# A change to a kernel

A Trainium2 kernel in Tile. Each change is traced through the code before it is run; then its result is given, and at the end why.

## The inputs

From the reference program:

~~~python
D_MODEL = 1024
BATCH = 1
SEQ = 512
DEPTH = 1
EPS = 1e-6
D_FF = 2816
MLA_HEADS = 8
MLA_Q_RANK = 384
MLA_KV_RANK = 256
MLA_NOPE = 64
MLA_ROPE = 32
MLA_V = 64
MLA_THETA = 10000.0
MLA_WIDTH = MLA_HEADS * MLA_V
DIL_HEADS = 8
DIL_HEAD_DIM = 64
DIL_PATTERNS = ((128, 1), (512, 4), (2048, 16))
DIL_WIDTH = DIL_HEADS * DIL_HEAD_DIM
ROPE_THETA = 500000.0
ROPE_DIM = DIL_HEAD_DIM // 4
N_BRANCH = 2
Q_BLOCK = 128
NEG = -1e30
IN_SPLITS = (MLA_Q_RANK, MLA_KV_RANK, MLA_ROPE, DIL_WIDTH, DIL_WIDTH, DIL_WIDTH, N_BRANCH * D_MODEL)
IN_DIM = int(sum(IN_SPLITS))
DEPTH_2 = 2
CHUNK = 64
N_MIXERS = 2
N_LAYERS_A = (DEPTH_2 + N_MIXERS - 1) // N_MIXERS
N_LAYERS_B = DEPTH_2 // N_MIXERS
CONV_A_WIDTH = 31
CONV_B_WIDTH = 3
N_GROUPS = 4
EXPERTS_PER_GROUP = 8
N_EXPERTS = N_GROUPS * EXPERTS_PER_GROUP
TOP_K = 2
D_EXPERT = D_MODEL // 2
ROUTE_BLOCK = 128
ALPHA = (2.0 * DEPTH_2) ** 0.25
BETA = (8.0 * DEPTH_2) ** -0.25
LN_EPS = 1e-5
_drawn_inputs = setup_inputs
def setup_inputs(seed=0):
    out = dict(first_inputs(seed))
    for name, value in second_inputs(seed + 1).items():
        if name != "x":
            out[name + "_2"] = value
    return out
def setup_inputs(seed=0):
    import zlib
    import numpy as np
    out = dict(_drawn_inputs(seed))
    spreads = {}
    factors = {'a_b_in_2': 8.0,
     'a_b_dw_2': 8.0,
     'a_ln_g_2': 8.0,
     'a_ln_b_2': 8.0,
     'a_b_out_2': 4.026,
     'ffn_ln_g_2': 2.944,
     'ffn_ln_b_2': 3.198,
     'r_b_group_2': 4.534,
     'r_b_expert_2': 5.727}
    for name, (base, spread) in spreads.items():
        noise = np.random.default_rng([zlib.crc32(name.encode()), seed]).standard_normal(out[name].shape)
        drawn = base * np.exp(spread * noise) if base else spread * noise
        out[name] = __import__('jax').numpy.asarray(drawn.astype(out[name].dtype))
    for name, factor in factors.items():
        out[name] = (out[name] * factor).astype(out[name].dtype)
    return out
~~~

## The kernel

This version passes the check below. Parts that the changes do not touch are left out, as marked.

~~~python
import math
from contextlib import ExitStack
import numpy as np
import concourse.bass as bass
import concourse.tile as tile
from concourse import mybir
from concourse.bass import ds
from concourse._compat import with_exitstack
F32 = mybir.dt.float32
F32R = mybir.dt.float32r
BF = mybir.dt.bfloat16
I32 = mybir.dt.int32
# ... lines 13 to 16 left out
P = 128
T = 512
D = 1024
DC = 8
DFF = 2816
EPS = 1e-6
# ... lines 23 to 25 left out
NSLAB = 22
# ... lines 27 to 42 left out
def layout(inp):
    r = {}
    def tiles(w, order=None, width=256):
# ... lines 46 to 52 left out
    taps = np.zeros((32, D), np.float32)
    taps[:31] = inp["a_w_dw_2"][0]
    taps = taps.reshape(8, 4, 8, 4, 32).transpose(1, 4, 2, 0, 3).reshape(P, 256)
# ... lines 56 to 77 left out
    r["a_in"], r["a_out"] = tiles(inp["a_w_in_2"][0]), tiles(inp["a_w_out_2"][0])
# ... lines 79 to 153 left out
    def job(self, fn, alloc=(), free=(), blocks=(), pieces=(), splits=None):
        self.jobs.append(dict(fn=fn, alloc=list(alloc), free=list(free), blocks=list(blocks), pieces=list(pieces)))
        return len(self.jobs) - 1
# ... lines 157 to 160 left out
        for j, job in enumerate(self.jobs):
# ... lines 162 to 170 left out
        for job in self.jobs:
# ... lines 172 to 174 left out
        for j, job in enumerate(self.jobs):
# ... lines 176 to 207 left out
def body(ctx, tc, A, out, stop=99, dbg=None):
    nc = tc.nc
    vec, act, pe, pool, sp = nc.vector, nc.scalar, nc.tensor, nc.gpsimd, nc.sync
    drv = Drv(NSLAB)
    S = {}
    cp = ctx.enter_context(tc.tile_pool(name="cp", bufs=1))
    slab = ctx.enter_context(tc.tile_pool(name="slab", bufs=NSLAB))
    wk = ctx.enter_context(tc.tile_pool(name="wk", bufs=9))
# ... lines 216 to 222 left out
    def w_(dt=F32, shape=(P, T)):
        return wk.tile(list(shape), dt, name=nm("w"), tag="w")
    def s_(n=16, dt=F32):
        return sm.tile([P, n], dt, name=nm("s"), tag="s")
    def mm_():
        return mmp.tile([P, T], F32, name=nm("mm"), tag="mm")
    def ax_():
        return axp.tile([P, T], F32, name=nm("ax"), tag="ax")
# ... lines 231 to 233 left out
        S[name] = slab.tile(list(shape), dt, name=nm(name), tag="slab")
# ... lines 235 to 250 left out
    def piece(name, src, kc, ncols=256):
        return dict(name=name, src=src, n=kc * ncols, pat="p (k n) -> p k n", dim=dict(k=kc))
    def blk(p, kc, c0, fn=None):
        return dict(piece=p, kc=kc, c0=c0, fn=fn)
    def run():
        print("slab peak without loads", drv.plan()[0])
        for job in drv.jobs:
# ... lines 258 to 266 left out
    def gemm(blocks, xh, xl, psums, mid=None):
# ... lines 268 to 282 left out
    onesf = cp.tile([P, P], F32, name="onesf")
# ... lines 284 to 292 left out
    def col(name, j):
        o = VOFF[name] + j
        return cols[:, o : o + 1]
    def mod(l, j, one=False):
        return (mods1 if one else mods)[:, l, j : j + 1]
    LNS = (("mix_ln_g_2", "mix_ln_b_2", 0, 0, 24), ("ffn_ln_g_2", "ffn_ln_b_2", 0, 1, 0), ("mix_ln_g_2", "mix_ln_b_2", 1, 1, 24))
    def mod_cols():
        flush()
        vec.tensor_tensor(gb, mods1[:, 0, 16:24], cols[:, VOFF["a_b_out_2"] : VOFF["a_b_out_2"] + 8], ALU.mult)
        for i, (g, b, l, lm, base) in enumerate(LNS):
            gc = cols[:, VOFF[g] + 8 * l : VOFF[g] + 8 * l + 8]
            bc = cols[:, VOFF[b] + 8 * l : VOFF[b] + 8 * l + 8]
            sc, sh = mods1[:, lm, base + 8 : base + 16], mods[:, lm, base : base + 8]
# ... lines 306 to 325 left out
    rwt = cp.tile([P, 2, DC, 36], F32, name="rwt")
# ... lines 327 to 333 left out
    def moe_consts():
# ... lines 335 to 342 left out
        act.dma_start(rows2, bass.AP(tensor=rw.tensor, offset=rw.offset + 2 * T, ap=[[0, P], [1, P]]))
        vec.tensor_copy(trib, tri)
        vec.memset(onesb, 1.0)
        pt = ax_()
        pe.transpose(pt[:, 0:P], rows2, ident)
# ... lines 348 to 385 stand in the diff
        return q
    def H(c):
        return S[f"h{c // 4}"][:, c % 4, :]
    def XH(c):
        return S[f"xh{c // 4}"][:, c % 4, :]
    def XL(c):
        return S[f"xl{c // 4}"][:, c % 4, :]
    SH4 = (P, 4, T)
    XAL = [(f"{a}{i}", SH4, F32R) for a in ("xh", "xl") for i in (0, 1)]
    XFR = [a[0] for a in XAL]
    def prep_rms(c, g, sq):
        x = H(c)
# ... lines 398 to 408 stand in the diff
        act.dma_start(cols, A["cols"])
        xv = A["xT"].rearrange("(c p) t -> p c t", p=P)
        for i in range(4):
            sp.dma_start(S[f"h{i // 2}"][:, 2 * (i % 2) : 2 * (i % 2) + 2, :], xv[:, 2 * i : 2 * i + 2, :])
        act.dma_start(cst, A["cst"])
        vec.memset(onesf, 1.0)
        vec.memset(mhalf, -0.5)
        act.activation(cact, cols[:, VOFF["c_2"] : VOFF["c_2"] + 8], AF.Silu)
        for i, n in enumerate(("ffn1_post_g", "ffn2_post_g")):
            vec.tensor_scalar(hpost[:, 8 * i : 8 * i + 8], cols[:, VOFF[n] : VOFF[n] + 8], 0.5, None, op0=ALU.mult)
    drv.job(start, alloc=[("h0", SH4, F32), ("h1", SH4, F32)])
    late_ = []
    def flush():
        todo = late_[:]
        late_.clear()
        for f in todo:
            f()
    def ada_side(l, j, p):
        acc = w_()[:, :256]
        for k in range(DC):
# ... lines 429 to 460 left out
        vec.tensor_scalar(kk, kk, M, M, op0=ALU.add, op1=ALU.subtract)
        for cc in (C1, C2, C3):
            vec.scalar_tensor_tensor(a, kk, -cc, a, op0=ALU.mult, op1=ALU.add)
        vec.tensor_scalar(a, a, tabc(i, 1), PI_LO, op0=ALU.add, op1=ALU.min)
# ... lines 465 to 482 left out
    def ffn(tag, wg, wu, wd):
# ... lines 484 to 493 left out
        def gu_job(cs):
            bl = []
            for c in cs:
                bl += [blk(gp[c // 2], DC, (c % 2) * P), blk(up[c // 2], DC, (c % 2) * P)]
            al = []
            for c in cs:
                n, o = hid_name(c)
                if o == 0:
                    al.append((n, (P, 2, 2, T), F32R))
            pc, side, al2 = take_side()
            def fn():
                ps = [mm_() for _ in bl]
                gemm(bl, XH, XL, ps)
                flush()
                R = st["R"]
                for i, c in enumerate(cs):
                    g = w_()
                    vec.tensor_tensor(g, ps[2 * i], R, ALU.mult)
                    s = w_()
                    act.activation(s, g, AF.Silu)
                    u = w_()
                    vec.tensor_tensor(u, ps[2 * i + 1], R, ALU.mult)
                    hd = w_()
                    vec.tensor_tensor(hd, u, s, ALU.mult)
                    act.activation(HID(c, 0), hd, AF.Copy)
                    vec.tensor_tensor(HID(c, 1), hd, f32(HID(c, 0)), ALU.subtract)
                if side:
                    side()
            fr = XFR if cs[-1] == 21 else []
            drv.job(fn, alloc=al + al2, free=fr, blocks=bl, pieces=pc)
        def d_jobs(q):
# ... lines 525 to 553 stand in the diff
        gu_job([0, 1])
        for c in range(2, 6):
            gu_job([c])
        for q in range(4):
            if q < 3:
                a, b = qs[q + 1]
                gu_job([a])
                d_jobs(q)
                for c in range(a + 1, b):
                    gu_job([c])
            else:
# ... lines 565 to 583 stand in the diff
                prep_rms(c, col(gname, c), st["sq"])
        return nxt
    def dump(name):
        if dbg and name in dbg:
            def fn():
                for c in range(DC):
                    sp.dma_start(dbg[name][c * P : (c + 1) * P, :], H(c))
            drv.job(fn)
    def dump2(name, sl, n=4):
        if dbg and name in dbg:
            def fn():
                for c in range(n):
                    a = S[sl][:, c, :]
                    sp.dma_start(dbg[name][c * P : (c + 1) * P, :], a.bitcast(F32) if a.dtype != F32 else a)
            drv.job(fn)
    n1 = rms_next("ffn1_pre_g")
    def first_prep():
        for c in range(DC):
            n1(c)
        n1(None)
    drv.job(first_prep, alloc=XAL)
# ... lines 605 to 615 left out
    def tblk(arr, j, kc=DC, width=256):
        per = width // P
        p = shared((arr, j // per), lambda: piece(f"{arr}{j // per}", A[arr][j // per], kc, width))
        return blk(p, kc, (j % per) * P)
    def gjob(bl, xh, xl, evac, alloc=(), free=(), mid=False):
        def fn():
            ps = [mm_() for _ in bl]
            gemm(bl, xh, xl, ps, flush if mid else None)
            flush()
            for i, p_ in enumerate(ps):
                evac(i, p_)
        drv.job(fn, alloc=alloc, free=free, blocks=bl)
    def proj(js, evac, alloc=(), free=()):
        gjob([tblk("w_in", j) for j in js], XH, XL, evac, alloc, free)
    def to_tok(src, dst, j):
        pt = ax_()
        for t in range(4):
            pe.transpose(pt[:, t * P : (t + 1) * P], src[:, t * P : (t + 1) * P], ident)
        act.activation(dst[:, :, j * P : (j + 1) * P], pt.rearrange("p (t f) -> p t f", t=4), AF.Copy)
    def ev_low(n, c, ps):
        t = S[n][:, c, :]
        vec.tensor_tensor(t, ps, st["R"], ALU.mult)
        if c == 0:
            st[n] = Sum()
        st[n].add(square(t))
    def CQ(c, i):
        return S[f"cqs{c // 2}"][:, c % 2, i, :]
    def CK(c, i):
# ... lines 644 to 650 stand in the diff
                for c in range(nch):
                    t = w_()
                    vec.scalar_tensor_tensor(t, S[src][:, c, :], col(g, c), R, op0=ALU.mult, op1=ALU.mult)
                    act.activation(dst(c, 0), t, AF.Copy)
                    vec.tensor_tensor(dst(c, 1), t, f32(dst(c, 0)), ALU.subtract)
        late_.append(apply)
    proj([0, 1, 2, 3], lambda i, ps: ev_low(*(("cqr", i) if i < 3 else ("ckr", 0)), ps),
         alloc=[("cqr", SH4, F32), ("ckr", SH4, F32)])
    def ev_kr(i, ps):
        if i == 0:
            ev_low("ckr", 1, ps)
            late_.append(low_stats)
        else:
            t = w_()
            vec.tensor_tensor(t, S["tab"][:, 1 + i, :], st["R"], ALU.mult)
# ... lines 666 to 672 left out
    def ev_d(name, j0, sc):
        def ev(i, ps):
            q0 = w_()
            vec.scalar_tensor_tensor(q0, ps, sc, st["R"], op0=ALU.mult, op1=ALU.mult)
# ... lines 677 to 688 left out
            vec.tensor_tensor(t, ps, st["R"], ALU.mult)
# ... lines 690 to 746 left out
    def turn(i):
        for kc in range(4):
            pt = ax_()
# ... lines 750 to 756 left out
        vn, on = ("vd", "ob") if i < 8 else ("va", "oa")
# ... lines 758 to 768 left out
    drv.job(ld_mask, alloc=[("mask", SH4, F32)])
    for i in range(17):
        al, fr = [], []
# ... lines 772 to 786 left out
        def fn(i=i):
            if i < 16:
                scores(i)
            if i:
                turn(i - 1)
                if i % 2 == 0:
                    values(i - 1)
            if i >= 13:
                for c in (2 * (i - 13), 2 * (i - 13) + 1):
                    prep_rms(c, col("mix_pre_g", c), None)
        drv.job(fn, alloc=al, free=fr)
    dump2("oah", "oah")
    dump2("obh", "obh")
    YAL = [(f"{a}{i}", SH4, F32R) for a in ("yh", "yl") for i in (0, 1)]
# ... lines 801 to 808 left out
    for c in range(DC):
        def ev_g(i, ps, c=c):
            t = w_()
            vec.tensor_tensor(t, ps, st["R"], ALU.mult)
            act.activation(t, t, AF.Sigmoid, bias=col("b_gate", 8 * i + c))
            st[f"gm{i}"] = t
        gjob([tblk("w_in", 20 + c), tblk("w_in", 28 + c)], XH, XL, ev_g, alloc=YAL if c == 0 else [],
             free=XFR if c == 7 else [])
        bl = [tblk("w_ba", c, 4, 512), tblk("w_bb", c, 4, 512)]
        def fn1(c=c, bl=bl):
            ps = [mm_() for _ in range(2)]
            m = [st["gm0"], st["gm1"]]
            for i, o in enumerate(("oa", "ob")):
                gemm(bl[i : i + 1], lambda k: S[o + "h"][:, k, :], lambda k: S[o + "l"][:, k, :], ps[i : i + 1])
# ... lines 823 to 826 left out
        drv.job(fn1, blocks=bl, free=["oah", "oal", "obh", "obl"] if c == 7 else [])
    def simple_out(arr, xh, xl, evac, frees, alloc):
        for a, b in ((0, 4), (4, 6), (6, 8)):
            gjob([tblk(arr, j) for j in range(a, b)], xh, xl, lambda i, ps, a=a: evac(a + i, ps),
                 alloc=alloc if a == 0 else [], free=frees if b == 8 else [], mid=True)
    def ev_mix(c, ps):
        f = S[f"mf{c // 4}"][:, c % 4, :]
# ... lines 834 to 840 stand in the diff
    if stop <= 2:
        run()
        return
    drv.job(moe_consts)
    ffn("r", A["ffn2_g"], A["ffn2_u"], A["ffn2_d"])
    while sides:
        pc, side, al = take_side()
        drv.job(side, pieces=pc, alloc=al)
    def ada_next(c):
        if c is not None:
# ... lines 851 to 855 left out
        return
    class Stat:
        def __init__(self, on_pe=False):
            self.on_pe = on_pe
# ... lines 860 to 896 stand in the diff
            vec.tensor_scalar(m, m, 0.0, LN_EPS, op0=ALU.max, op1=ALU.add)
            r = s_(8)
            pool.tensor_tensor(r[:, 0:4], m, mhalf, op=ALU.pow)
# ... lines 900 to 911 stand in the diff
    def conv_a():
        def U(s, g):
            return S[f"ua{s}"][:, 1024:1564] if g == 0 else S[f"ub{s}"][:, 540 * (g - 1) : 540 * g]
        def W(s):
# ... lines 916 to 920 left out
        drv.job(zero, alloc=[(n, (P, w), F32) for n, w in (("ua0", 1564), ("ub0", 1620), ("ua1", 1564), ("ub1", 1620))])
        def taps(c):
            o = CWOFF + 32 * c
            pool.tensor_tensor(W(c % 2), eye32.rearrange("p (o m) -> p o m", o=1).to_broadcast([P, 32, 32]),
                               cols[:, o : o + 32].rearrange("p (i o) -> p i o", o=1).to_broadcast([P, 32, 32]), op=ALU.mult)
        def conv(c):
            s = c % 2
            ps = mm_()
            for j in range(8):
                for g in range(4):
                    pe.matmul(ps[32 * g : 32 * g + 32, :], W(s)[:, 4 * j + g, :], U(s, g)[:, 4 * j : 4 * j + T],
                              start=(j == 0), stop=(j == 7))
            o = CV(c)
            b = col("a_b_dw_2", c)
            if c == 0:
                st["ln"] = Stat()
                act.activation(o, ps, AF.Identity, bias=b)
                def first():
                    st["ln"].shift(o)
                    vec.tensor_tensor(o, o, st["ln"].sh, ALU.subtract)
                    st["ln"].add(o)
                late_.append(first)
# ... lines 943 to 976 stand in the diff
            L.rows()
            for c in range(DC):
                z = L.apply(c, CV(c))
                act.activation(z, z, AF.Silu, bias=col("a_ln_b_2", c), scale=col("a_ln_g_2", c))
                to_y(c, z)
        drv.job(ln, alloc=YAL, free=["cv0", "cv1"])
    NAT = [(f"nat{i}", (P, 2, D), F32) for i in range(2)]
    def ev_res(l):
        def nat(t):
            return S[f"nat{t // 2}"][:, t % 2, :]
        def turn_rows(hf):
            for t in range(4):
                pt = mm_()
                for c in range(4):
                    pe.transpose(pt[:, c * P : (c + 1) * P], H(4 * hf + c)[:, t * P : (t + 1) * P], ident)
                if hf:
                    st[f"nt{t}"] = pt
                else:
                    act.activation(nat(t)[:, 0:T], pt, AF.Copy)
        def router(c):
            for t in range(4):
                pe.matmul(st["pl"][:, t * 36 : (t + 1) * 36], H(c)[:, t * P : (t + 1) * P], rwt[:, l, c, :],
                          start=(c == 0 and t == 0), stop=(c == DC - 1), skip_group_check=True)
        def ev(c, ps):
            vec.scalar_tensor_tensor(H(c), ps, mod(l, 16 + c, True), H(c), op0=ALU.mult, op1=ALU.add)
            if c == 0:
                L = st["ln"] = Stat()
# ... lines 1004 to 1027 left out
    def rows_out(l):
        r = st["ln"].r
        for t in range(4):
            sc, b = r[:, t : t + 1], r[:, 4 + t : 5 + t]
# ... lines 1032 to 1035 left out
    def conv_b():
        for c in range(DC):
            bl = [tblk("b_in", 8 * i + c) for i in range(3)]
            def fn(c=c, bl=bl):
                ps = [mm_() for _ in bl]
                gemm(bl, XH, XL, ps)
                g = w_()
                act.activation(g, ps[1], AF.Copy)
                up = slab.tile([P, 2 + T], F32, name=nm("up"), tag="slab")
                vec.memset(up[:, 0:2], 0.0)
                vec.tensor_tensor(up[:, 2:], ps[2], g, ALU.mult)
                o = w_()
                vec.tensor_scalar(o, up[:, 0:T], col("b_w_dw_2", c), None, op0=ALU.mult)
                for j in (1, 2):
                    vec.scalar_tensor_tensor(o, up[:, j : j + T], col("b_w_dw_2", 8 * j + c), o, op0=ALU.mult, op1=ALU.add)
                vec.tensor_tensor(o, ps[0], o, ALU.mult)
                to_y(c, o)
            al = YAL + [("up_", SH4, F32), ("up2_", SH4, F32)] if c == 0 else []
# ... lines 1054 to 1061 left out
    def route(l, pl):
# ... lines 1063 to 1065 left out
        L = lg[:, 0:144].rearrange("p (t n) -> p t n", t=4)
# ... lines 1067 to 1081 left out
        vec.tensor_reduce(gm, G, axis=AX.X, op=ALU.max)
# ... lines 1083 to 1087 left out
        vec.tensor_scalar(w4, w4b, 0.0, BIGI, op0=ALU.is_lt, op1=ALU.mult)
# ... lines 1089 to 1091 left out
        vec.tensor_reduce(gi, W4, axis=AX.X, op=ALU.min)
        vec.tensor_tensor(W4, i4, b3(gi, 4), ALU.not_equal)
        vec.tensor_scalar(w4, w4, NEG, None, op0=ALU.mult)
        W4x = w4.rearrange("p (t n o) -> p t n o", t=4, o=1).to_broadcast([P, 4, 4, 8])
        vec.tensor_tensor(W1.rearrange("p t (g e) -> p t g e", g=4), E.rearrange("p t (g e) -> p t g e", g=4), W4x, ALU.add)
        m1, m2, e1 = s_(4), s_(4), s_(4)
# ... lines 1098 to 1127 left out
        def row(i):
            pb = ax_()
# ... lines 1130 to 1138 left out
        def rest():
            c2 = cnt.rearrange("p (a b) -> p a b", b=2)
            fl = s_(16)
            vec.tensor_tensor(fl.rearrange("p (a o) -> p a o", o=1), c2[:, :, 0:1], c2[:, :, 1:2], ALU.max)
            fi = s_(16, I32)
            vec.tensor_scalar(fi, fl, 64.0, None, op0=ALU.is_gt)
            rb["flag"] = fi
            d, e, q = s_(4), s_(4), s_(4)
            act.activation(w4c, w4b, AF.Exp)
            vec.tensor_tensor(d, m2, m1, ALU.subtract)
            act.activation(e, d, AF.Exp)
            vec.tensor_reduce(gs, w4c.rearrange("p (t n) -> p t n", t=4), axis=AX.X, op=ALU.add)
            vec.tensor_scalar(q, e, 1.0, None, op0=ALU.add)
            vec.tensor_tensor(q, q, gs, ALU.mult)
            vec.reciprocal(cw[:, 8:12], q)
            vec.tensor_tensor(cw[:, 12:16], cw[:, 8:12], e, ALU.mult)
            row(2)
            row(3)
        return rest
    def slot_index(sc):
        rw = S["rowsl"]
        wc = s_(4)
        ix = s_(1, I32)
        j1 = w_()
        for i in range(2):
# ... lines 1164 to 1172 stand in the diff
                                     accum_out=wc[:, i : i + 1])
        vec.tensor_tensor(wc[:, 2:3], wc[:, 0:1], wc[:, 1:2], ALU.add)
        return wc[:, 2:3]
    def slot_onehot(sc, pt):
        rw = S["rowsl"]
        vec.tensor_scalar(pt, rw[:, 0, :], sc, None, op0=ALU.is_equal)
        vec.scalar_tensor_tensor(pt, rw[:, 1, :], sc, f32(pt), op0=ALU.is_equal, op1=ALU.add)
    def fetch(l, ix, xx):
        pool.indirect_dma_start(out=xx[:, 0, :], out_offset=None, in_=hrow[l][:, :],
                                in_offset=bass.IndirectOffsetOnAxis(ap=ix[:, :1], axis=0))
    def to_xe(l, xx):
        for h in range(2):
            pt = ax_()
            for k in range(4):
                o = (4 * h + k) * P
                pe.transpose(pt[:, k * P : (k + 1) * P], xx[:, 0, o : o + P], ident)
            for k in range(4):
                c = 4 * h + k
                o, i = xx[:, 1, c * P : (c + 1) * P], pt[:, k * P : (k + 1) * P]
                if h:
                    vec.tensor_scalar(o, i, lnc(2 * l, 0, c), lnc(2 * l, 1, c), op0=ALU.mult, op1=ALU.add)
                else:
                    act.activation(o, i, AF.Identity, bias=lnc(2 * l, 1, c), scale=lnc(2 * l, 0, c))
    def gate_up(half, xe, wts, pg, pu):
        for k4 in range(4):
            k = 4 * half + k4
            for ps, w in ((pg, wts[0:2]), (pu, wts[2:4])):
                for s in range(2):
                    o = k * P + 64 * s
                    pe.matmul(ps[64 * s : 64 * s + 64, :], xe[:, 1, o : o + 64], w[s][:, k4, :],
                              start=(k == 0), stop=(k == DC - 1))
    def hidden_a(pg, pu):
        s = w_()
        act.activation(s, pg, AF.Silu)
# ... lines 1207 to 1209 left out
    def hidden_b(hd, ht):
        pt = ax_()
        for k in range(4):
            pe.transpose(pt[:, k * P : (k + 1) * P], hd[:, k * P : (k + 1) * P], ident)
        act.activation(ht, pt, AF.Copy)
    def down(half, ht, wts, pd):
        for k2 in range(2):
            k = 2 * half + k2
            for n in range(2):
                for s in range(2):
                    pe.matmul(pd[n][64 * s : 64 * s + 64, :], ht[:, k * P + 64 * s : k * P + 64 * s + 64],
                              wts[s][:, k2, n * T : (n + 1) * T], start=(k == 0), stop=(k == 3))
    def weigh(pd, wc, ye):
        for n in range(2):
# ... lines 1224 to 1234 stand in the diff
    def whole_a(l, sc, xx, wg, wu, ht):
        fetch(l, slot_index(sc), xx)
        to_xe(l, xx)
        pg, pu = mm_(), mm_()
        for h in range(2):
            gate_up(h, xx, wg[h] + wu[h], pg, pu)
        hidden_b(hidden_a(pg, pu), ht)
    def whole_b(l, sc, ye, wd, ht):
        wc = slot_weight(sc)
        pt = w_(F32R)
        slot_onehot(sc, pt)
        pd = [mm_(), mm_()]
# ... lines 1247 to 1253 stand in the diff
            return dict(name=nme, src=src, n=2048, pat="p (k n) -> p k n", dim=dict(k=kc))
        def pieces(e):
            return ([epiece(f"g{l}_{e}_{h}", eg[e][h], 4) for h in range(2)],
                    [epiece(f"u{l}_{e}_{h}", eu[e][h], 4) for h in range(2)],
                    [epiece(f"d{l}_{e}_{h}", ed[e][h], 2) for h in range(2)])
        def prep():
            st["ln"].end()
            flush()
            st["rest"] = route(l, st["pl"])
        def residual():
            L, i = st["ln"], 2 * l
            L.rows()
            for c in range(DC):
                z = L.apply(c, H(c))
                act.activation(H(c), z, AF.Identity, bias=lnc(i, 3, c), scale=lnc(i, 2, c))
        NPAIR = 16
        ET = mybir.EngineType
        ENG = (ET.PE, ET.Activation, ET.DVE, ET.Pool)
        drv.job(prep, alloc=[("rowsl", SH4, F32)], free=["nat0", "nat1"])
        XX = [(f"xx{l}_{i}", HNAT, F32) for i in range(2)]
        XV = [(f"xv{l}", HNAT, F32)]
        YE = [(f"ye{l}_{i}", HNAT, F32R) for i in range(2)]
        cur = [dict() for _ in range(NPAIR)]
        ex = [(pieces(2 * p), pieces(2 * p + 1)) for p in range(NPAIR)]
        def more(c, engines=ENG[:3]):
            for arm in tc.Switch({e: c["v"] for e in engines}, 2):
                if arm == 1:
                    yield
        def ahead(p):
            if p >= NPAIR:
                return
            c = cur[p]
            c["sc"], c["sc2"] = s_(1), s_(1)
            vec.tensor_scalar(c["sc"], pcol[:, 0:1], float(2 * p * T), None, op0=ALU.add)
            vec.tensor_scalar(c["sc2"], pcol[:, 0:1], float(2 * p * T + 64), None, op0=ALU.add)
            fetch(l, slot_index(c["sc"]), S[f"xx{l}_{p % 2}"])
        def ahead2(p):
            if p >= NPAIR:
                return
            c = cur[p]
            c["v"] = nc.values_load(rb["flag"][0:1, p : p + 1], engines=ENG, min_val=0, max_val=1)
            for _ in more(c, (ET.DVE, ET.Pool)):
                fetch(l, slot_index(c["sc2"]), S[f"xv{l}"])
        def begin():
            ahead(0)
            ahead(1)
            st["rest"]()
            ahead2(0)
            to_xe(l, S[f"xx{l}_0"])
        MAXB = 8
        tab = {}
        def rest_table():
            cnt = rb["cnt"]
            eid, base, cum, nb = s_(MAXB), s_(MAXB), s_(32), s_(32)
            eidi, nbi = s_(MAXB, I32), s_(1, I32)
            tab.update(eidi=eidi, nbi=nbi, base=base)
# ... lines 1310 to 1312 left out
            vec.tensor_tensor_scan(cum, onesf[:, 0:32], nb, 0.0, op0=ALU.mult, op1=ALU.add)
            tmp = s_(32)
            exs = s_(32)
            vec.tensor_tensor(exs, cum, nb, ALU.subtract)
            for i in range(MAXB):
# ... lines 1318 to 1320 left out
                vec.tensor_reduce(base[:, i : i + 1], tmp, axis=AX.X, op=ALU.max)
            vec.tensor_scalar(eid, eid, 31.0, None, op0=ALU.min)
            it = rows[:, 128 : 128 + MAXB]
            vec.tensor_tensor(base, it, base, ALU.subtract)
            vec.tensor_scalar(base, base, 128.0, 128.0, op0=ALU.mult, op1=ALU.add)
            vec.scalar_tensor_tensor(base, eid, 512.0, base, op0=ALU.mult, op1=ALU.add)
            vec.tensor_copy(eidi, eid)
            vec.tensor_copy(nbi, cum[:, 31:32])
        def rest():
            nblk = nc.values_load(tab["nbi"][0:1, 0:1], min_val=0, max_val=MAXB)
            with tc.For_i(0, nblk) as i:
                e = sp.value_load(tab["eidi"][0:1, ds(i, 1)], min_val=0, max_val=31)
                wt = {}
                for nme, src, kc in (("g", eg, 4), ("u", eu, 4), ("d", ed, 2)):
                    for h in range(2):
                        t = slab.tile([P, 2048], F32, name=nm("lw"), tag="slab")
                        v = t.rearrange("p (k n) -> p k n", k=kc)
                        sp.dma_start(v, src[ds(e, 1)].rearrange("a h p k n -> h p (a k) n")[h])
                        wt[nme, h] = v
                bs = s_(1)
                vec.tensor_copy(bs, tab["base"][:, ds(i, 1)])
                sc = s_(1)
                vec.tensor_tensor(sc, pcol[:, 1:2], bs, ALU.add)
                ht = w_()
# ... lines 1345 to 1350 stand in the diff
        for p in range(NPAIR):
            pA, pB = ex[p]
            c = cur[p]
            def gu_w(h, pA=pA, pB=pB):
                return [pA[0][h]["t"], pB[0][h]["t"], pA[1][h]["t"], pB[1][h]["t"]]
# ... lines 1356 to 1361 stand in the diff
                    gate_up(0, S[f"xv{l}"], gu_w(0), c["pg2"], c["pu2"])
                c["wc"] = slot_weight(c["sc"])
# ... lines 1364 to 1378 stand in the diff
            def f2(p=p, pA=pA, pB=pB, c=c):
                c["pd"] = [mm_(), mm_()]
                down(0, c["ht"], [pA[2][0]["t"], pB[2][0]["t"]], c["pd"])
                if p + 1 < NPAIR:
                    to_xe(l, S[f"xx{l}_{(p + 1) % 2}"])
# ... lines 1384 to 1393 stand in the diff
            if p == NPAIR - 1:
# ... lines 1395 to 1409 stand in the diff
            L.end()
            L.rows()
            for c in range(DC):
                z = L.apply(c, H(c))
                if last:
                    o = w_()
                    act.activation(o, z, AF.Identity, bias=col("ffn_ln_b_2", 8 + c), scale=col("ffn_ln_g_2", 8 + c))
                    sp.dma_start(out[c * P : (c + 1) * P, :], o)
                else:
                    t = w_()
                    vec.tensor_scalar(t, z, lnc(1, 0, c), lnc(1, 1, c), op0=ALU.mult, op1=ALU.add)
                    act.activation(XH(c), t, AF.Copy)
                    vec.tensor_tensor(XL(c), t, f32(XH(c)), ALU.subtract)
                    act.activation(H(c), z, AF.Identity, bias=lnc(1, 3, c), scale=lnc(1, 2, c))
        drv.job(ffn_ln, alloc=[] if last else XAL)
# ... lines 1425 to 1459 left out
~~~

## The check

Each version is built for the chip and then run in the instruction-level simulator with its race detector on. The run must end, and the outputs must be finite and agree with the reference within bounds. A version can fail by a data race, a semaphore race, a deadlock, NaN or inf, wrong values, a read of memory that it has not written, or a refusal by the build. The simulator fills memory that was never written with NaN and refuses most reads of bytes that still belong to an earlier tile. Tile gives a tile its slot at its first write; tiles of one tag take their slots in the order in which the code first writes them, while other ready work may be reordered; a deadlock over slots is found when the kernel is built.

## Change 1, to the kernel above

~~~diff
--- before.py
+++ after.py
@@ -348,38 +348,51 @@
         vec.tensor_copy(pcol[:, 0:1], pt[:, 0:1])
         pe.transpose(pt[:, P : 2 * P], rows[:, 128:256], ident)
         vec.tensor_copy(pcol[:, 1:2], pt[:, P : P + 1])
-    def token_cols(ssum):
-        ps = ax_()
-        for t in range(4):
-            pe.matmul(ps[:, t : t + 1], ssum[:, t * P : (t + 1) * P], onesf[:, 0:1], start=True, stop=True)
-        return ps[:, 0:4]
-    def bcast(c4):
+    def token_cols(sums, ps=None):
+        ps, begun = (ps, True) if ps is not None else (ax_(), False)
+        parts = [x.parts() for x in sums]
+        for j in range(2):
+            for i, p in enumerate(parts):
+                if j < len(p):
+                    for t in range(4):
+                        pe.matmul(ps[:, 4 * i + t : 4 * i + t + 1], p[j][:, t * P : (t + 1) * P], onesf[:, 0:1],
+                                  start=not begun, stop=(j == len(p) - 1), skip_group_check=True)
+                        begun = True
+        return ps[:, 0 : 4 * len(sums)]
+    def bcast(c4, copy=True):
         pb = ax_()
         for t in range(4):
             pe.transpose(pb[:, t * P : (t + 1) * P], c4[:, t : t + 1].to_broadcast([P, P]), ident)
+        if not copy:
+            return pb
         r = w_()
         act.activation(r, pb, AF.Copy)
         return r
-    def rstd_cols(ssum, n, eps):
-        ps = token_cols(ssum)
+    def rstd_cols(sums, n, eps):
+        ps = token_cols([sums])
         v = s_(4)
         vec.tensor_scalar(v, ps, 1.0 / n, eps, op0=ALU.mult, op1=ALU.add)
         r = s_(4)
         pool.tensor_tensor(r, v, mhalf, op=ALU.pow)
         return r
-    def rstd(ssum, n, eps):
-        return bcast(rstd_cols(ssum, n, eps))
+    def rstd(sums, n, eps, copy=True):
+        return bcast(rstd_cols(sums, n, eps), copy)
     class Sum:
         def __init__(self, eng=None):
             self.t = None
             self.eng = eng or vec
-        def add(self, x):
+            self.last = None
+        def add(self, x, final=False):
             if self.t is None:
                 self.t = x
+            elif final:
+                self.last = x
             else:
                 n = w_()
                 self.eng.tensor_tensor(n, self.t, x, op=ALU.add)
                 self.t = n
+        def parts(self):
+            return [x for x in (self.t, self.last) if x is not None]
     def square(x):
         q = w_()
         act.activation(q, x, AF.Square)
@@ -398,11 +411,12 @@
         act.activation(XH(c), x, AF.Copy, scale=g)
         vec.scalar_tensor_tensor(XL(c), x, g, f32(XH(c)), op0=ALU.mult, op1=ALU.subtract)
         if sq is not None:
-            sq.add(square(x))
+            sq.add(square(x), c == DC - 1)
     def prep_ada(c, l, base):
         t = w_()
-        vec.tensor_scalar(t, H(c), mod(l, base + 8 + c, True), mod(l, base + c), op0=ALU.mult, op1=ALU.add)
-        act.activation(XH(c), t, AF.Copy)
+        sc, sh = mod(l, base + 8 + c, True), mod(l, base + c)
+        act.activation(XH(c), H(c), AF.Identity, bias=sh, scale=sc)
+        act.activation(t, H(c), AF.Identity, bias=sh, scale=sc)
         vec.tensor_tensor(XL(c), t, f32(XH(c)), ALU.subtract)
     st = {}
     def start():
@@ -525,29 +539,32 @@
             a, b = qs[q]
             kq = b - a
             jobs = []
-            for n2 in range(4):
-                p = piece(f"{tag}d{q}_{n2}", wd[n2, :, a:b, :], kq)
-                bl = [blk(p, kq, 0), blk(p, kq, P)]
-                al = [(f"{tag}f{n2 // 2}", SH4, F32)] if q == 0 and n2 % 2 == 0 else []
+            for ns in ([(0,), (1,), (2,), (3,)] if q < 3 else [(0, 1), (2,), (3,)]):
+                bl, al = [], []
+                for n2 in ns:
+                    p = piece(f"{tag}d{q}_{n2}", wd[n2, :, a:b, :], kq)
+                    bl += [blk(p, kq, 0), blk(p, kq, P)]
+                    if q == 0 and n2 % 2 == 0:
+                        al.append((f"{tag}f{n2 // 2}", SH4, F32))
                 pc, side, al2 = take_side()
-                def fn(q=q, n2=n2, bl=bl, side=side, a=a):
+                def fn(q=q, n0=ns[0], bl=bl, side=side, a=a):
                     ps = [mm_() for _ in bl]
                     gemm(bl, lambda k: HID(a + k, 0), lambda k: HID(a + k, 1), ps)
                     flush()
-                    for i in range(2):
-                        c = 2 * n2 + i
+                    for i, p_ in enumerate(ps):
+                        c = 2 * n0 + i
                         f = S[f"{tag}f{c // 4}"][:, c % 4, :]
                         if q == 0:
-                            act.activation(f, ps[i], AF.Copy)
+                            act.activation(f, p_, AF.Copy)
                         else:
-                            vec.tensor_tensor(f, ps[i], f, ALU.add)
+                            vec.tensor_tensor(f, p_, f, ALU.add)
                         if q == 3:
                             if c == 0:
                                 st["fsq"] = Sum(vec)
-                            st["fsq"].add(square(f))
+                            st["fsq"].add(square(f), c == DC - 1)
                     if side:
                         side()
-                fr = [f"{tag}hid{q}_{i}" for i in range((kq + 1) // 2)] if n2 == 3 else []
+                fr = [f"{tag}hid{q}_{i}" for i in range((kq + 1) // 2)] if ns[-1] == 3 else []
                 jobs.append((fn, al + al2, fr, bl, pc))
             for fn, al, fr, bl, pc in jobs:
                 drv.job(fn, alloc=al, free=fr, blocks=bl, pieces=pc)
@@ -565,19 +582,19 @@
                 d_jobs(q)
     def post_rms(tag, gcol, nxt, frees=(), alloc=()):
         def fn():
-            R = rstd(st["fsq"].t, D, EPS)
+            R = rstd(st["fsq"], D, EPS, False)
             for c in range(DC):
                 f = S[f"{tag}f{c // 4}"][:, c % 4, :]
                 t = w_()
                 vec.scalar_tensor_tensor(t, f, gcol(c), R, op0=ALU.mult, op1=ALU.mult)
-                vec.tensor_tensor(H(c), H(c), t, ALU.add)
+                (pool if c % 2 else vec).tensor_tensor(H(c), H(c), t, op=ALU.add)
                 nxt(c)
             nxt(None)
         drv.job(fn, alloc=list(alloc), free=[f"{tag}f0", f"{tag}f1"] + list(frees))
     def rms_next(gname):
         def nxt(c):
             if c is None:
-                st["R"] = rstd(st["sq"].t, D, EPS)
+                st["R"] = rstd(st["sq"], D, EPS)
             else:
                 if c == 0:
                     st["sq"] = Sum(pool)
@@ -644,7 +661,7 @@
         return S["cks"][:, c, i, :]
     LOW = (("cqr", 384, 3, "q_norm_g", CQ), ("ckr", 256, 2, "kv_norm_g", CK))
     def low_stats():
-        rs = [rstd_cols(st[src].t, n, EPS) for src, n, _, _, _ in LOW]
+        rs = [rstd_cols(st[src], n, EPS) for src, n, _, _, _ in LOW]
         def apply():
             for (src, n, nch, g, dst), r in zip(LOW, rs):
                 R = bcast(r)
@@ -834,7 +851,7 @@
         act.activation(f, ps, AF.Copy)
         if c == 0:
             st["fsq"] = Sum()
-        st["fsq"].add(square(f))
+        st["fsq"].add(square(f), c == DC - 1)
     simple_out("w_out", YH, YL, ev_mix, YFR, [("mf0", SH4, F32), ("mf1", SH4, F32)])
     post_rms("m", lambda c: col("mix_post_g", c), rms_next("ffn2_pre_g"), alloc=XAL)
     dump("h2")
@@ -860,37 +877,27 @@
             self.s, self.q = Sum(pool), Sum(pool if on_pe else vec)
             self.ps = ax_() if on_pe else None
             self.n = 0
-            self.last = (None, None)
         def shift(self, y0):
             pb = ax_()
             pe.matmul(pb, onesf, y0, start=True, stop=True)
             self.sh = w_()
             act.activation(self.sh, pb, AF.Copy, scale=1.0 / P)
         def add(self, y, final=False):
-            if final:
-                self.last = (y, square(y))
-                return
             if self.on_pe:
                 for t in range(4):
                     pe.matmul(self.ps[:, t : t + 1], y[:, t * P : (t + 1) * P], onesf[:, 0:1],
                               start=(self.n == 0 and t == 0), stop=(self.n == DC - 1), skip_group_check=True)
             else:
-                self.s.add(y)
-            self.q.add(square(y))
+                self.s.add(y, final)
+            self.q.add(square(y), final)
             self.n += 1
         def end(self):
-            ps = self.ps or ax_()
-            parts = [[x for x in (a.t, b) if x is not None] for a, b in zip((self.s, self.q), self.last)]
-            begun = self.on_pe
-            for j in range(2):
-                for i in range(2):
-                    if j < len(parts[i]):
-                        for t in range(4):
-                            pe.matmul(ps[:, 4 * i + t : 4 * i + t + 1], parts[i][j][:, t * P : (t + 1) * P], onesf[:, 0:1],
-                                      start=not begun, stop=(j == len(parts[i]) - 1), skip_group_check=True)
-                            begun = True
+            ps = token_cols([self.s, self.q], self.ps) if not self.on_pe else None
+            if self.on_pe:
+                ps = self.ps[:, 0:8]
+                token_cols([self.q], self.ps[:, 4:8])
             v = s_(8)
-            vec.tensor_scalar(v, ps[:, 0:8], 1.0 / D, None, op0=ALU.mult)
+            vec.tensor_scalar(v, ps, 1.0 / D, None, op0=ALU.mult)
             m = s_(4)
             vec.tensor_tensor(m, v[:, 0:4], v[:, 0:4], ALU.mult)
             vec.tensor_tensor(m, v[:, 4:8], m, ALU.subtract)
@@ -900,12 +907,15 @@
             vec.scalar_tensor_tensor(r[:, 4:8], v[:, 0:4], -1.0, r[:, 0:4], op0=ALU.mult, op1=ALU.mult)
             self.r = r
         def rows(self):
-            self.R = bcast(self.r[:, 0:4])
-            self.N = bcast(self.r[:, 4:8])
+            self.p = [bcast(self.r[:, 4 * i : 4 * i + 4], False) for i in range(2)]
+            self.R, self.N = w_(), w_()
+            for x, p in zip((self.R, self.N), self.p):
+                act.activation(x, p, AF.Copy)
         def apply(self, c, y):
             z = w_()
-            vec.tensor_tensor(z, y, self.R, ALU.mult)
-            (pool if c % 2 else vec).tensor_tensor(z, z, self.N, op=ALU.add)
+            R, N = self.p if c == 0 else (self.R, self.N)
+            vec.tensor_tensor(z, y, R, ALU.mult)
+            (pool if c % 2 else vec).tensor_tensor(z, z, N, op=ALU.add)
             return z
     def CV(c):
         return S[f"cv{c // 4}"][:, c % 4, :]
@@ -943,34 +953,39 @@
             else:
                 vec.scalar_tensor_tensor(o, ps, b, st["ln"].sh, op0=ALU.add, op1=ALU.subtract)
                 st["ln"].add(o, c == DC - 1)
-        for c in range(DC + 1):
-            bl = [tblk("a_in", c), tblk("a_in", 8 + c)] if c < DC else []
-            def fn(c=c, bl=bl):
-                if c < DC:
-                    ps = [mm_() for _ in bl]
+        def gate(c, pa, pg):
+            s = c % 2
+            sg, u = w_(), w_()
+            act.activation(sg, pg, AF.Sigmoid, bias=col("a_b_in_2", 8 + c))
+            vec.scalar_tensor_tensor(u, pa, col("a_b_in_2", c), sg, op0=ALU.add, op1=ALU.mult)
+            taps(c)
+            for g in range(4):
+                for k in range(4):
+                    n = min(T, 510 + k)
+                    d = U(s, g)[32 * k : 32 * k + 32, 30 - k : 30 - k + n]
+                    x = u[32 * g : 32 * g + 32, 0:n]
+                    if (4 * g + k) % 8 < 5:
+                        vec.tensor_copy(d, x)
+                    else:
+                        act.activation(d, x, AF.Copy)
+        for cs, before, after in [((0, 1), (), ()), ((2,), (0,), (1,))] + [((c,), (), (c - 1,)) for c in range(3, 8)] + [((), (), (7,))]:
+            bl = [b for c in cs for b in (tblk("a_in", c), tblk("a_in", 8 + c))]
+            def fn(cs=cs, before=before, after=after, bl=bl):
+                ps = [mm_() for _ in bl]
+                if bl:
                     gemm(bl, XH, XL, ps)
                 flush()
-                if c < DC:
-                    s = c % 2
-                    sg, u = w_(), w_()
-                    act.activation(sg, ps[1], AF.Sigmoid, bias=col("a_b_in_2", 8 + c))
-                    vec.scalar_tensor_tensor(u, ps[0], col("a_b_in_2", c), sg, op0=ALU.add, op1=ALU.mult)
-                    taps(c)
-                    for g in range(4):
-                        for k in range(4):
-                            n = min(T, 510 + k)
-                            d = U(s, g)[32 * k : 32 * k + 32, 30 - k : 30 - k + n]
-                            x = u[32 * g : 32 * g + 32, 0:n]
-                            if (4 * g + k) % 8 < 5:
-                                vec.tensor_copy(d, x)
-                            else:
-                                act.activation(d, x, AF.Copy)
-                if c:
-                    conv(c - 1)
-                if c < DC:
+                for c in before:
+                    conv(c)
+                flush()
+                for i, c in enumerate(cs):
+                    gate(c, ps[2 * i], ps[2 * i + 1])
+                for c in after:
+                    conv(c)
+                for c in cs:
                     vec.tensor_scalar(H(c), H(c), ALPHA, gb[:, c : c + 1], op0=ALU.mult, op1=ALU.add)
-            drv.job(fn, blocks=bl, alloc=[("cv0", SH4, F32), ("cv1", SH4, F32)] if c == 0 else [],
-                    free=XFR if c == 7 else (["ua0", "ub0", "ua1", "ub1"] if c == 8 else []))
+            drv.job(fn, blocks=bl, alloc=[("cv0", SH4, F32), ("cv1", SH4, F32)] if 0 in cs else [],
+                    free=XFR if 7 in cs else (["ua0", "ub0", "ua1", "ub1"] if 7 in after else []))
         def ln():
             L = st["ln"]
             L.end()
@@ -1164,9 +1179,9 @@
             vec.scalar_tensor_tensor(j1, rw[:, i, :], sc, tokr, op0=ALU.is_equal, op1=ALU.mult, accum_out=wc[:, i : i + 1])
         vec.tensor_tensor(ix, wc[:, 0:1], wc[:, 1:2], ALU.add)
         return ix
-    def slot_weight(sc):
+    def slot_weight(sc, wc=None):
         rw = S["rowsl"]
-        wc = s_(4)
+        wc = s_(4) if wc is None else wc
         j1 = w_()
         for i in range(2):
             vec.scalar_tensor_tensor(j1, rw[:, i, :], sc, rw[:, 2 + i, :], op0=ALU.is_equal, op1=ALU.mult,
@@ -1224,11 +1239,12 @@
             a = slice(n * T, (n + 1) * T)
             act.activation(ye[:, 0, a], pd[n], AF.Copy, scale=wc)
             vec.scalar_tensor_tensor(ye[:, 1, a], pd[n], wc, f32(ye[:, 0, a]), op0=ALU.mult, op1=ALU.subtract)
-    def combine(l, ptile, ye, each=None):
+    def combine(l, terms, each=None):
         for c in range(DC):
             py = mm_()
-            for i in range(2):
-                pe.matmul(py, ye[:, i, c * P : (c + 1) * P], ptile, start=(i == 0), stop=(i == 1))
+            for n, (pt, ye) in enumerate(terms):
+                for i in range(2):
+                    pe.matmul(py, ye[:, i, c * P : (c + 1) * P], pt, start=(n == i == 0), stop=(i == 1 and n == len(terms) - 1))
             vec.scalar_tensor_tensor(H(c), py, mod(l, 40 + c, True), H(c), op0=ALU.mult, op1=ALU.add)
             if each:
                 each(c)
@@ -1247,7 +1263,7 @@
         for h in range(2):
             down(h, ht, wd[h], pd)
         weigh(pd, wc, ye)
-        combine(l, pt, ye)
+        combine(l, [(pt, ye)])
     def moe(l, last):
         eg, eu, ed = A["e_w_gate_2"][l], A["e_w_up_2"][l], A["e_w_down_2"][l]
         def epiece(nme, src, kc):
@@ -1345,6 +1361,20 @@
                 whole_a(l, sc, S[f"xx{l}_0"], [[wt["g", h]] * 2 for h in range(2)], [[wt["u", h]] * 2 for h in range(2)], ht)
                 whole_b(l, sc, S[f"ye{l}_0"], [[wt["d", h]] * 2 for h in range(2)], ht)
         LW = [(f"lw{l}{i}_", (P, 2048), F32) for i in range(6)]
+        def close(p):
+            c = cur[p]
+            main = (c["pt"], S[f"ye{l}_{p % 2}"])
+            over = (c["pt2"], S[f"ye{l}_{(p + 1) % 2}"])
+            for arm in tc.Switch({e: c["v"] for e in ENG[:3]}, 2):
+                if arm == 0:
+                    if p < NPAIR - 1:
+                        combine(l, [main])
+                else:
+                    pd = [mm_(), mm_()]
+                    for h in range(2):
+                        down(h, c["ht2"], [e[2][h]["t"] for e in ex[p]], pd)
+                    weigh(pd, c["wc2"][:, 2:3], over[1])
+                    combine(l, [main, over] if p < NPAIR - 1 else [over])
         drv.job(begin, alloc=XX + XV + YE)
         drv.job(residual)
         dump(f"xm{l}")
@@ -1356,6 +1386,8 @@
             def f0(p=p, c=c, gu_w=gu_w):
                 c["pg"], c["pu"] = mm_(), mm_()
                 gate_up(0, S[f"xx{l}_{p % 2}"], gu_w(0), c["pg"], c["pu"])
+                if p:
+                    close(p - 1)
                 c["pg2"], c["pu2"] = mm_(), mm_()
                 for _ in more(c):
                     to_xe(l, S[f"xv{l}"])
@@ -1364,15 +1396,15 @@
             def f1(p=p, c=c, gu_w=gu_w):
                 gate_up(1, S[f"xx{l}_{p % 2}"], gu_w(1), c["pg"], c["pu"])
                 hd = hidden_a(c["pg"], c["pu"])
-                c["ht2"] = w_()
+                c["ht"], c["ht2"] = w_(), w_()
+                c["pt"], c["pt2"] = w_(F32R), w_(F32R)
+                c["wc2"] = s_(4)
                 for _ in more(c):
                     gate_up(1, S[f"xv{l}"], gu_w(1), c["pg2"], c["pu2"])
                     hidden_b(hidden_a(c["pg2"], c["pu2"]), c["ht2"])
-                if p:
-                    combine(l, cur[p - 1]["pt"], S[f"ye{l}_{(p - 1) % 2}"])
-                c["ht"] = w_()
+                    slot_onehot(c["sc2"], c["pt2"])
+                    slot_weight(c["sc2"], c["wc2"])
                 hidden_b(hd, c["ht"])
-                c["pt"] = w_(F32R)
                 slot_onehot(c["sc"], c["pt"])
                 ahead(p + 2)
                 ahead2(p + 1)
@@ -1384,10 +1416,7 @@
             def f3(p=p, pA=pA, pB=pB, c=c):
                 down(1, c["ht"], [pA[2][1]["t"], pB[2][1]["t"]], c["pd"])
                 weigh(c["pd"], c["wc"], S[f"ye{l}_{p % 2}"])
-            def m2(p=p, pA=pA, pB=pB, c=c):
-                for _ in more(c):
-                    whole_b(l, c["sc2"], S[f"ye{l}_{(p + 1) % 2}"], [[pA[2][h]["t"], pB[2][h]["t"]] for h in range(2)], c["ht2"])
-            drv.job(f0, pieces=[pA[0][0], pB[0][0], pA[1][0], pB[1][0]])
+            drv.job(f0, pieces=[pA[0][0], pB[0][0], pA[1][0], pB[1][0]] + (ex[p - 1][0][2] + ex[p - 1][1][2] if p else []))
             drv.job(f1, pieces=[pA[0][1], pB[0][1], pA[1][1], pB[1][1]])
             if p == 1:
                 drv.job(lambda: rest_table())
@@ -1395,15 +1424,15 @@
                 drv.job(lambda: rest(), alloc=LW, free=[a[0] for a in LW])
             drv.job(f2, pieces=[pA[2][0], pB[2][0]])
             drv.job(f3, pieces=[pA[2][1], pB[2][1]])
-            drv.job(m2, pieces=[x for e in (pA, pB) for x in e[2]])
         def tail():
             L = st["ln"] = Stat(True)
             def each(c):
                 if c == 0:
                     L.shift(H(0))
                 vec.tensor_tensor(H(c), H(c), L.sh, ALU.subtract)
-                L.add(H(c))
-            combine(l, cur[NPAIR - 1]["pt"], S[f"ye{l}_{(NPAIR - 1) % 2}"], each)
+                L.add(H(c), c == DC - 1)
+            combine(l, [(cur[NPAIR - 1]["pt"], S[f"ye{l}_{(NPAIR - 1) % 2}"])], each)
+        drv.job(lambda: close(NPAIR - 1), pieces=ex[NPAIR - 1][0][2] + ex[NPAIR - 1][1][2])
         drv.job(tail, free=["rowsl"] + [a[0] for a in XX + XV + YE])
         def ffn_ln():
             L = st["ln"]
~~~

### Trace

1. Hunks in order.
- `token_cols`/`bcast`/`rstd`/`Sum`: sums may carry two parts; a broadcast may stay in its PSUM "ax" tile.
- `prep_rms` passes a final flag. `prep_ada` uses two ACT Identity ops on H.
- `d_jobs`: at q=3 pieces 0 and 1 share a job (four "mm" tiles); final flag added.
- `post_rms`: R read from PSUM, odd H adds on Pool. `rms_next`, `low_stats`, `ev_mix` pass Sum objects or flags.
- `Stat`: delegates to Sum and `token_cols`; `rows` holds two "ax" tiles; `apply` reads PSUM at c=0.
- `conv_a`: chunks 0 and 1 share a job; convs shifted.
- `slot_weight` takes a tile; `combine` takes a list of terms.
- `moe`: new `close`, called in `f0` of the next pair; `m2` removed; "w" tiles ht, ht2, pt, pt2 and "s" tile wc2; down pieces stay until the next `f0`. `tail` passes a final flag.

2. `token_cols` with one Sum and no ps. Does one start suffice for four columns? t=0 has `start=not begun` True, clearing the bank's written bits on all quadrants. Columns 1 to 3 then come with start False on clear bits and overwrite, as the Trainium skill's PSUM page describes. At j=1 the bits are set, so the second part adds. With two Sums, columns 4 to 7 also first meet clear bits. Values hold.

3. The `on_pe` case. `self.ps` columns 0:4 start with `start=(self.n == 0 and t == 0)`; n counts 0..7, and stop falls at n=7, in the final call. `token_cols([self.q], self.ps[:, 4:8])` has begun True and i=0, so it writes physical columns 4..7, whose bits that start cleared. `ps = self.ps[:, 0:8]` is fully written when DVE reads it. `shift` takes a different "ax" tile. Closed.

4. Final flag. In `Sum.add`, t is set at c=0 and `last` at c=7; `parts` returns both. `ev_low` never passes final: one part, with stop at `j == len(p) - 1` = 0. In `Stat`, s keeps y itself as last, which in `conv_a` is CV(7), a slab tile unchanged until `ln` applies. The squares are "w" tiles held until `end`: sh, s.t, q.t and one square stay, under nine slots even with sg and u.

5. PSUM operands. In `post_rms` the DVE op takes f from SBUF, a column pointer and R from PSUM: one PSUM tensor. The following add is Pool for odd c, but its operands are H and t, both SBUF. In `apply`, `R, N = self.p if c == 0`, and c=0 goes to vec, not Pool, so GpSimd never meets PSUM; each instruction has one PSUM input. ACT copies the same banks in `rows` while DVE reads them at c=0: could two readers collide? Both touch one tile across two engines, and Tile's same-bank tracking serializes them.

6. "ax" slots. `rows` writes two tiles before either copy. The depth is in left-out lines. In `post_rms`, R's tile has its last read before `nxt(None)` takes one for sums, then one for the broadcast. In `ffn_ln`, `end` reads the statistics tile before `rows` writes. Two slots suffice everywhere printed. Whether the pool has two cannot be formed from the printed lines; no printed line suggests a depth of one.

7. `prep_ada`: XH is F32R and t is F32, both from scale*H+bias on ACT with per-partition columns; XL = t − f32(XH) keeps the residue. Closed.

8. `d_jobs` q=3: ns=(0,1) gives four blocks and n0=0, so c=2*0+i covers 0..3; (2,) gives 4,5; (3,) gives 6,7 and frees hid via `ns[-1] == 3`. Four "mm" tiles match `gu_job([0, 1])`. One `take_side` call fewer is made per ffn; `while sides:` would drain any leftovers after ffn2, ahead of the second block. Closed on what is printed.

9. `conv_a` by hand. Job (0,1): `gate(0)` fills U(0),W(0), `gate(1)` U(1),W(1). Job (2,): gemm, `conv(0)`, flush, `gate(2)` into slot 0, `conv(1)`. Is `st["ln"].sh` written before `conv(1)` reads it? `conv(0)` appends `first` to `late_` and the second `flush()` runs it. Job 3: `gate(3)` into slot 1 after `conv(1)`, then `conv(2)`. Job 7: `gate(7)`, `conv(6)`, frees XFR. Last job: bl empty, `conv(7)`, frees ua/ub. Peak "mm" is four in the first job and three in job 2. H(c) is scaled once per c. Order holds.

10. MoE, pair p. `f1(p)` writes ht2, pt2 and wc2 in the flagged arm and pt always. `f3(p)` weighs into ye[p%2]. `f0(p+1)` calls `close(p)`: `over` is ye[(p+1)%2]. Does that buffer still hold unread terms? Its content came from pair p−1, consumed by `close(p-1)` in `f0(p)`; its next writer is `f3(p+1)`, after `close(p)`. For p=0 it is simply unwritten, and arm 1 writes it by `weigh` before `combine`. Tiles written only in an arm are read only in the arm of the same `c["v"]`.

11. Arm engines. `close` switches on PE, ACT and DVE; `down`, `weigh` and `combine` use exactly these. The register for v(p+1) is loaded in `f1(p)` while v(p) is alive, an overlap of two that removed `m2` also had. v(p+2) comes in `f1(p+1)`, after `close(p)`.

12. `combine`: start is `n == i == 0`, stop at the last i of the last term; two terms give four matmuls into one bank, one start. H is updated once. Pair 15: arm 0 empty, arm 1 combines [over], `tail` combines main with ye1. No term is lost or doubled.

13. `rest` stands between `f1(15)` and `f2(15)`. It uses ye0 and xx0. Is ye0 still owed? `close(14)` in `f0(15)` consumed it, and `close(15)` writes ye0 only after `rest`. xx0 belonged to pair 14, finished. Closed.

14. "w" slots. Peak in `f1`: hd, then s, hd2, ht2, pt2, j1 within the arm; later ht2, pt2, ht, pt, j1. In `rest`, ht, ht2, pt, pt2 stay, plus its own ht, s, hd or pt, j1: about eight of nine. The left-out lines of `hidden_a` could add one at most briefly; s and hd are dead before pt. No cycle appears.

15. "s" slots: wc2 lives from `f1(p)` to `close(p)`, while sc2(p), formerly read in `m2`, now ends in `f1(p)`. At `ahead(p+2)` the count stays as it was; wc(p), one of those two, four sc tiles, wc and ix are among the live tiles. At `rest_table` and `rest` it is also equal.

16. "mm" in `f0`: pg, pu live, then in an arm pd twice, then py once pd is read, then pg2, pu2: four at once.

17. Slab: h 2, rowsl 1, xx 2, xv 1, ye 2 = 8 of 22. `f0(p)` lists four gate/up pieces and the four down pieces of p−1, eight more, leaving six. `e[2][h]["t"] for e in ex[p]` names those same piece objects, loaded for `f2` and `f3`. `rest` adds six LW slots after `f0(15)` has freed the old four. Fits.

18. Weighing: every new read has its writer before it, and no engine meets an illegal operand. The riskiest access is `over` in `close`; it closes because `f0(p+1)` calls `close(p)` ahead of `f3(p+1)`'s `weigh`. What remains open is only pool depth in left-out lines ("ax", "mm"), where needs do not visibly grow past two and four. The forecast is a pass.

Verdict before the run: it passes the check (chance of passing: 80 in 100).

### Result

The version deadlocked.

~~~text
DeadlockException: Deadlock detected!
Tile w_2671_15886 (needed by I-15846, BassTileLoopBlock from kernel.py::1347) is waiting for a slot of tag 'w' of pool 'wk' (bufs=9); only 4 of that tag's slots are held (by w_2650_15786, w_2651_15787, w_2652_15788, w_2653_15789), but this control-flow block can't start until as many are free as its body uses.
If the tiles on a line above must be live at the same time, raise bufs= for their tag or give some of them another tag.
  line 1485, in kernel: with tile.TileContext(nc, schedule_with_timeline_sim=True) as tc:
~~~

## Trying a fix

The message names tag 'w': four of nine slots are held, and the loop block needing w_2671 cannot start with the remaining five. Counting diff lines puts 1347 at `For_i` in `rest`. Held there are pair 15's `ht`, `ht2`, `pt` and the new `pt2`; formerly only three. The body calls `w_` for `ht`, two `j1`, `s` and `pt`, plus likely `hd` in left-out lines: six, more than the trace's live peak allows for. Allocating `c["pt2"]` in `f1` while `close` waits beyond `rest` set it off: the holders are released only by later jobs. A repair must run the loop after those reads. Moving `rest` behind `close(NPAIR - 1)` leaves only `pt` for `tail`, and keeps the precomputed overflow operands; recomputing `pt2` in `close` would not.

~~~diff
--- before.py
+++ after.py
@@ -1421,6 +1421,4 @@
             if p == 1:
                 drv.job(lambda: rest_table())
-            if p == NPAIR - 1:
-                drv.job(lambda: rest(), alloc=LW, free=[a[0] for a in LW])
             drv.job(f2, pieces=[pA[2][0], pB[2][0]])
             drv.job(f3, pieces=[pA[2][1], pB[2][1]])
@@ -1434,4 +1432,5 @@
             combine(l, [(cur[NPAIR - 1]["pt"], S[f"ye{l}_{(NPAIR - 1) % 2}"])], each)
         drv.job(lambda: close(NPAIR - 1), pieces=ex[NPAIR - 1][0][2] + ex[NPAIR - 1][1][2])
+        drv.job(lambda: rest(), alloc=LW, free=[a[0] for a in LW])
         drv.job(tail, free=["rowsl"] + [a[0] for a in XX + XV + YE])
         def ffn_ln():
~~~

At the moved loop only `pt` holds a 'w' slot, leaving eight for about six. `close(15)` has finished with ye0 before the loop rewrites it; `tail` still finds ye1 and `pt`. Eight resident slabs plus six LW make 14 of 22, with pair 15's down pieces already released. The updates of H only add, so their order is free. Left-out prefetch planning and a second fault hidden behind the deadlock remain the risks. Chance of passing: 77 in 100.

The patched version passed the check.

The run confirms that the build now orders the instructions and that the simulated outputs agree; it was not run on a chip. The patch cures the fault for the check. It gives up the loop's earlier place, before pair 15's `f2` and `f3`. "A repair must run the loop after those reads" is too strong: allocating and filling `pt2` in `close`'s arm is another place to mend, untested. The sixth tile, `hd`, is a guess at left-out lines.

## Why change 1 failed

The message gives the deciding rule: a control-flow block "can't start until as many are free as its body uses". The loop waits for slots, while the readers that would release them wait behind the loop.

Before the change `ht`, `ht2` and `pt` already spanned this loop, and six free slots sufficed. Five did not, so the body needs exactly six. No slot was spare, and `pt2` took one of the six.

On a chip. The build stops while the instructions are being ordered, so no program exists and nothing reaches a chip.

The trace in hindsight. Step 14 went wrong: "In `rest`, ht, ht2, pt, pt2 stay, plus its own ht, s, hd or pt, j1: about eight of nine". It found the four held tiles but treated the body as straight-line code, where `s` and `hd` die before `pt`, so that slots pass from one tile to the next. This loop block must find its whole need free at entry.

The printed code showed the risk. `rest` calls `slot_index`, `hidden_a`, `slot_weight` and `w_(F32R)` besides `ht = w_()`, and the passing version already kept three tiles across it. One more crossing tile against `bufs=9` was the number to test.

Step 18 then named only "ax" and "mm" as open, although "w" was the tag whose long-lived count had grown. Step 13 checked `ye` and `xx` at the same position, and its ordering claim stands, but it did not ask which "w" tiles wait for jobs after the loop. Step 16 likewise counts tiles as straight-line code; the patched version leaves `f0` and its pieces as they were and passes, so the needs of `f0` fit, while the six LW slots of step 17 are tested only at the loop's new place.

To carry over. When a change keeps one more tile of a tag live across a Tile control-flow block such as a loop, add the tiles whose last readers have to wait behind the block, and cannot be reordered ahead of it, to what its body needs free at entry, and compare with `bufs`; the peak found by walking the body line by line can be too low.
